# A change to a kernel

A Trainium2 kernel in Tile for eight cores. Each change is traced through the code before it is run; then its result is given, and at the end why.

## The inputs

From the reference program:

~~~python
D_MODEL = 1024
BATCH = 1
SEQ = 512
DEPTH = 1
CHUNK = 64
N_META = 16
D_CONV = D_MODEL // 4
CONV_WIDTH = 31
N_Q_HEADS = 8
N_KV_HEADS = 2
HEAD_DIM = 64
D_ATTN = N_Q_HEADS * HEAD_DIM
D_KV = N_KV_HEADS * HEAD_DIM
WINDOW = 128
N_PREV_CHUNKS = WINDOW // CHUNK - 1
N_HGRN_HEADS = 4
HGRN_DIM = 64
D_HGRN = N_HGRN_HEADS * HGRN_DIM
D_MIX = D_CONV + D_ATTN + D_HGRN
IN_SPLITS = (2 * D_CONV, D_ATTN, D_KV, D_KV, D_HGRN, D_HGRN, D_HGRN, D_HGRN)
D_IN_PROJ = 2 * D_CONV + D_ATTN + 2 * D_KV + 4 * D_HGRN
N_GROUPS = 4
EXPERTS_PER_GROUP = 8
N_EXPERTS = N_GROUPS * EXPERTS_PER_GROUP
TOP_K = 2
D_EXPERT = D_MODEL // 4
EPS = 1e-6
kernel_name = "hymba_chunked_conv_swa_hgrn2_hmoe"
_drawn_inputs = setup_float32
def setup_float32(seed: int = 0) -> dict:
    key = jax.random.key(0)
    ks = jax.random.split(key, 24)
    def n(k, shape, scale):
        return scale * jax.random.normal(k, shape, jnp.float32)
    return {
        "x": n(ks[0], (BATCH, SEQ, D_MODEL), 1.0),
        "meta_tokens": n(ks[1], (N_META, D_MODEL), 1.0),
        "mix_norm": 1.0 + n(ks[2], (DEPTH, D_MODEL), 0.02),
        "w_in": n(ks[3], (DEPTH, D_MODEL, D_IN_PROJ), D_MODEL ** -0.5),
        "conv_dw_w": n(ks[4], (DEPTH, CONV_WIDTH, D_CONV), CONV_WIDTH ** -0.5),
        "conv_dw_b": n(ks[5], (DEPTH, D_CONV), 0.02),
        "conv_ln_g": 1.0 + n(ks[6], (DEPTH, D_CONV), 0.02),
        "conv_ln_b": n(ks[7], (DEPTH, D_CONV), 0.02),
        "attn_sinks": n(ks[8], (DEPTH, N_Q_HEADS), 0.5),
        "hgrn_lb_logits": n(ks[9], (DEPTH, D_HGRN), 0.5),
        "hgrn_norm_g": 1.0 + n(ks[10], (DEPTH, D_HGRN), 0.02),
        "w_out": n(ks[11], (DEPTH, D_MIX, D_MODEL), D_MIX ** -0.5),
        "ffn_norm": 1.0 + n(ks[12], (DEPTH, D_MODEL), 0.02),
        "w_router_group": n(ks[13], (DEPTH, D_MODEL, N_GROUPS), D_MODEL ** -0.5),
        "b_router_group": n(ks[14], (DEPTH, N_GROUPS), 0.01),
        "w_router_expert": n(ks[15], (DEPTH, D_MODEL, N_EXPERTS), D_MODEL ** -0.5),
        "b_router_expert": n(ks[16], (DEPTH, N_EXPERTS), 0.01),
        "w_exp_gate": n(ks[17], (DEPTH, N_EXPERTS, D_MODEL, D_EXPERT), D_MODEL ** -0.5),
        "w_exp_up": n(ks[18], (DEPTH, N_EXPERTS, D_MODEL, D_EXPERT), D_MODEL ** -0.5),
        "w_exp_down": n(ks[19], (DEPTH, N_EXPERTS, D_EXPERT, D_MODEL), D_EXPERT ** -0.5),
        "final_norm": 1.0 + n(ks[20], (D_MODEL,), 0.02),
    }
def setup_float32(seed=0):
    import zlib
    import numpy as np
    out = dict(_drawn_inputs(seed))
    spreads = {}
    factors = {'conv_ln_g': 9.369,
     'conv_ln_b': 3.949,
     'attn_sinks': 15.319,
     'hgrn_norm_g': 11.845,
     'b_router_group': 11.442,
     'b_router_expert': 12.745,
     'final_norm': 8.67,
     'ffn_norm': 2.673}
    for name, (base, spread) in spreads.items():
        noise = np.random.default_rng([zlib.crc32(name.encode()), seed]).standard_normal(out[name].shape)
        drawn = base * np.exp(spread * noise) if base else spread * noise
        out[name] = __import__('jax').numpy.asarray(drawn.astype(out[name].dtype))
    for name, factor in factors.items():
        out[name] = (out[name] * factor).astype(out[name].dtype)
    return out
def setup_inputs():
    return {k: jnp.asarray(v).astype(jnp.bfloat16) for k, v in setup_float32(0).items()}
~~~

## The kernel

This version passes the check below. Parts that the changes do not touch are left out, as marked.

~~~python
import numpy as np
import ml_dtypes
import concourse.tile as tile
import concourse.bass as bass
# ... lines 5 to 10 stand in the diff
AF = mybir.ActivationFunctionType
AX = mybir.AxisListType
G8 = [list(range(8))]
EPS = 1e-6
C = 96
# ... lines 16 to 18 left out
def _consts():
    bf = ml_dtypes.bfloat16
    r = np.arange(128)
    ident = np.eye(128)
    iota1 = np.tile(np.arange(1, C + 1)[None], (128, 1))
    lt = (r[:, None] < r[None, :])
    i4 = np.tile(np.eye(32), (4, 1))
# ... lines 26 to 31 left out
    dist = np.full((128, 4, 208), 1.0e9, np.float32)
    for j in range(4):
        for rr in range(128):
            qc = 2 * j + rr // 64
            qpos = 16 + 128 * j + rr
            kk = 128 * j - 64 + np.arange(192)
# ... lines 38 to 53 left out
def kernel(tc, ins, outs):
# ... lines 55 to 61 left out
    V, S, P, T = nc.vector, nc.scalar, nc.gpsimd, nc.tensor
# ... lines 63 to 65 left out
    with tc.sbuf_pool(name="sb", bufs=1) as sb, tc.psum_pool(name="ps", bufs=1) as pp:
        shared = {"X": "s1", "fin_": "s1", "xTb": "s1", "part": "s2", "whi": "s2", "XgT": "s3", "xt": "s3", "Yg": "s4", "wt": "s4", "Z0": "s5", "wlo": "s5",
                  "tg": "s6", "dist": "s6", "sgl": "s7", "sm": "s7", "jk": "s9", "sqj": "s9"}
        def st(shape, dt, name):
            return sb.tile(shape, dt, name=name, tag=shared.get(name, name))
        def pb(name, n=512, dt=F32):
            return pp.tile([128, n], dt, name=name, tag="b", bufs=4)
        def ph(name):
            return pp.tile([128, 2, 512], F32, name=name, tag="h", bufs=2)
        pid = nc.sync.partition_id()
# ... lines 76 to 78 left out
        D_ = nc.sync.dma_start
# ... lines 80 to 83 left out
        S.dma_start(out=xt[0:16, 4, :], in_=ins["meta_tokens"][:, :])
        NCB = 128 * 3 + 32 + C + 64
        cb = st([128, NCB], BF, "cb")
        D_(out=cb[:], in_=cb_d[:, :])
        ident, lt, pqb, i4 = cb[:, 0:128], cb[:, 128:256], cb[:, 256:384], cb[:, 384:416]
# ... lines 89 to 91 left out
        D_(out=gm8[:], in_=ins["mix_norm"][0, :].rearrange("(k p) -> k p", p=128))
        gf8 = st([8, 128], BF, "gf8")
        D_(out=gf8[:], in_=ins["ffn_norm"][0, :].rearrange("(k p) -> k p", p=128))
        w_in = ins["w_in"]
        wt = st([128, 8, 480], BF, "wt")
# ... lines 97 to 108 left out
        cwn = st([8, 4, 32], BF, "cwn")
        V.memset(cwn[:], 0.0)
        cdw = ins["conv_dw_w"]
        D_(out=cwn[0:7], in_=cdw[0, 0:28, bass.ds(pid * 32, 32)].rearrange("(m j) c -> m j c", j=4))
        D_(out=cwn[7:8, 0:3, :], in_=cdw[0, 28:31, bass.ds(pid * 32, 32)].rearrange("(m j) c -> m j c", m=1))
        masks = st([128, 6, 128], U8, "masks")
        D_(out=masks[:], in_=mask_d[:, :].rearrange("p (l t) -> p l t", l=6))
        dist = st([128, 4, 208], F32, "dist")
        D_(out=dist[:], in_=dist_d[:, :].rearrange("p (j t) -> p j t", j=4))
        oh8 = st([128, 8], F32, "oh8")
        D_(out=oh8[:], in_=eye_d[bass.ds(pid, 1), :].to_broadcast([128, 8]))
        slope = st([128, 1], F32, "slope")
        D_(out=slope[:], in_=slope_d[bass.ds(pid, 1), :].to_broadcast([128, 1]))
        sink_b = st([128, 1], BF, "sink_b")
        D_(out=sink_b[:], in_=ins["attn_sinks"][0:1, bass.ds(pid, 1)].to_broadcast([128, 1]))
        ngb = st([128, 32], BF, "ngb")
        D_(out=ngb[:], in_=ins["hgrn_norm_g"][0:1, bass.ds(pid * 32, 32)].to_broadcast([128, 32]))
        cvb = st([64, 3, 256], BF, "cvb")
        D_(out=cvb[:, 0, :], in_=ins["conv_dw_b"][0:1, :].to_broadcast([64, 256]))
        D_(out=cvb[:, 1, :], in_=ins["conv_ln_g"][0:1, :].to_broadcast([64, 256]))
        D_(out=cvb[:, 2, :], in_=ins["conv_ln_b"][0:1, :].to_broadcast([64, 256]))
        wo = st([128, 8, 1024], BF, "wo")
        w_out = ins["w_out"]
        D_(out=wo[:, 0:2, :], in_=w_out[0, 0:256, :].rearrange("(k p) n -> p k n", p=128))
# ... lines 133 to 136 left out
        wgu = st([128, 4, 8, 512], BF, "wgu")
        wdn = st([128, 4, 2, 1024], BF, "wdn")
        def load_expert(g, after=None):
            if after is not None:
                P.tensor_copy(wgu[0:1, g, 0, 0:1], after)
                P.tensor_copy(wgu[0:1, g, 0, 256:257], after)
                P.tensor_copy(wdn[0:1, g, 0, 0:1], after)
            D_(out=wgu[:, g, :, 0:256], in_=ins["w_exp_gate"][0, bass.ds(pid + 8 * g, 1), :, :].rearrange("e (k p) f -> p (e k) f", p=128))
            D_(out=wgu[:, g, :, 256:512], in_=ins["w_exp_up"][0, bass.ds(pid + 8 * g, 1), :, :].rearrange("e (k p) f -> p (e k) f", p=128))
            D_(out=wdn[:, g], in_=ins["w_exp_down"][0, bass.ds(pid + 8 * g, 1), :, :].rearrange("e (k p) f -> p (e k) f", p=128))
        load_expert(0)
        x_own = st([128, 2, 256], BF, "x_own")
        gffn = st([128, 256], BF, "gffn")
        gfin = st([128, 256], BF, "gfin")
        wr = st([128, 8, 36], BF, "wr")
        D_(out=wr[:, :, 0:4], in_=ins["w_router_group"][0].rearrange("(k p) e -> p k e", p=128))
        D_(out=wr[:, :, 4:36], in_=ins["w_router_expert"][0].rearrange("(k p) e -> p k e", p=128))
        for q in range(4):
            cs = slice(256 * q, 256 * q + 256)
            D_(out=x_own[32 * q:32 * q + 32, :, :], in_=x[0, bass.ds(pid * 64, 64), cs].rearrange("(j t) f -> t j f", j=2))
            D_(out=gffn[32 * q:32 * q + 32, :], in_=ins["ffn_norm"][0:1, cs].to_broadcast([32, 256]))
            D_(out=gfin[32 * q:32 * q + 32, :], in_=ins["final_norm"][cs].rearrange("(o d) -> o d", o=1).to_broadcast([32, 256]))
        rb_b = st([64, 36], BF, "rb_b")
        D_(out=rb_b[:, 0:4], in_=ins["b_router_group"][0:1, :].to_broadcast([64, 4]))
        D_(out=rb_b[:, 4:36], in_=ins["b_router_expert"][0:1, :].to_broadcast([64, 32]))
        load_expert(1)
        ones_b = st([128, 128], BF, "ones_b")
        V.memset(ones_b[:], 1.0)
# ... lines 165 to 168 left out
        warm = st([128, 512], BF, "warm")
# ... lines 170 to 173 left out
        ATh = st([128, 4, 128], BF, "ATh")
        ATl = st([128, 4, 128], BF, "ATl")
        P.memset(ATh[:], 0.0)
        P.memset(ATl[:], 0.0)
        D = st([128, 4, 32], F32, "D")
        P.memset(D[:], 0.0)
        EMh = st([128, 512], BF, "EMh")
# ... lines 181 to 199 stand in the diff
        P.tensor_copy(pqf[:], pqb)
        xTb = st([128, 8, 528], BF, "xTb")
        gmp = pb("gmp", 8, BF)
        T.transpose(gmp[:, 0:8], gm8[:], ident[0:8, 0:8])
        gmix = st([128, 8], F32, "gmix")
        V.tensor_copy(gmix[:], gmp[:, 0:8])
        sqj = st([128, 1024], BF, "sqj")
        for a in (0, 1, 2, 3, 4):
            M = 128 if a < 4 else 16
            c0 = 16 + 128 * a if a < 4 else 0
            xp = pb("xp", 1024, BF)
            for k in range(8):
# ... lines 212 to 228 stand in the diff
        rsH = st([128, 272], F32, "rsH")
        S.activation(rsH[0:64, :], rsp[0:64, 0, 0:272], AF.Copy, scale=0.5)
        S.activation(rsH[64:128, 0:16], rsp[64:128, 0, 0:16], AF.Copy, scale=0.5)
        S.activation(rsH[64:128, 16:272], rsp[64:128, 1, 0:256], AF.Copy, scale=0.5)
# ... lines 233 to 255 stand in the diff
        S.activation(tf[:], uf[:], AF.Tanh)
        f = st([128, 272], F32, "f")
        V.tensor_scalar(f[:], tf[:], 0.5, 0.5, ALU.mult, ALU.add)
        kk = st([128, 272], F32, "kk")
        V.tensor_scalar(kk[:], tf[:], -0.5, 0.5, ALU.mult, ALU.add)
        uq = st([128, 256], F32, "uq")
        V.tensor_mul(uq[:], pq_[:, 16:272], rsH[:, 16:272])
        tq = st([128, 256], F32, "tq")
# ... lines 264 to 269 stand in the diff
            nb = 256 // (2 * m)
            fv = Fs[m].rearrange("p (n h) -> p n h", h=2)
            Fn = st([128, nb], F32, "F%d" % m)
# ... lines 273 to 295 stand in the diff
                hs = slice(64 * H, 64 * H + 64)
                for b2 in range(2):
                    for i in range(4):
                        c = b2 * 128 + i * 32
                        T.matmul(pl[32 * i:32 * i + 32, H, b2 * 32:b2 * 32 + 32], kt[hs, c:c + 32], qt[hs, c:c + 32], start=True, stop=True, tile_position=(64 * H, 32 * i))
            return lambda: V.copy_predicated(D[:].rearrange("p (h b) t -> p h (b t)", h=2), masks[:, li, :].rearrange("p (h t) -> p h t", h=2), pl[:, :, 0:64])
        def split(hi_, lo_, src):
            S.copy(hi_, src)
            V.tensor_sub(lo_, src, hi_)
# ... lines 305 to 313 left out
        while m <= 128:
            nb = 256 // (2 * m)
            if m <= 16:
                now = [small_level({1: 1, 2: 2, 4: 3, 8: 4, 16: 5}[m], K, Q)]
                if m == 16:
# ... lines 319 to 325 stand in the diff
                for H in range(2):
                    hs = slice(64 * H, 64 * H + 64)
# ... lines 328 to 337 left out
                def store(m=m, pl=pl):
                    if m == 32:
                        for i in (0, 2):
                            r_, c_ = slice(32 * i, 32 * i + 32), slice(32 * i + 32, 32 * i + 64)
# ... lines 342 to 353 left out
            fv = Fs[m].rearrange("p (n h) -> p n h", h=2)
            S.copy(vw(Qn)[:, :, 0, :], vw(Q)[:, :, 0, :])
            V.tensor_mul(vw(Qn)[:, :, 1, :], vw(Q)[:, :, 1, :], fv[:, :, 0:1].to_broadcast([128, nb, m]))
            V.tensor_mul(vw(Kn)[:, :, 0, :], vw(K)[:, :, 0, :], fv[:, :, 1:2].to_broadcast([128, nb, m]))
            P.tensor_copy(vw(Kn)[:, :, 1, :], vw(K)[:, :, 1, :])
            Q, K = Qn, Kn
            for fn in late:
# ... lines 361 to 366 stand in the diff
        T.matmul(pl[0:16, 1, 0:256], Km[64:128, :], Q[64:128, :], start=True, stop=True, tile_position=(64, 0))
        split(EMh[0:16, :].rearrange("p (h t) -> p h t", h=2), EMl[0:16, :].rearrange("p (h t) -> p h t", h=2), pl[0:16, :, 0:256])
        for fn in late:
            fn()
        pl = ph("pl256")
# ... lines 372 to 415 stand in the diff
        gg = st([128, 4, 32], F32, "gg")
        ug = st([128, 4, 32], F32, "ug")
        for a in (4, 0, 1, 2, 3):
            pv = pb("pv")
            M = 128 if a < 4 else 16
            c0 = 16 + a * 128 if a < 4 else 0
            for k in range(8):
                lv = xTb[:, k, c0:c0 + M]
                T.matmul(pv[0:M, 0:160], lv, whi[:, k, 192:352], start=(k == 0), stop=(k == 7), skip_group_check=True)
                if k < 7:
# ... lines 426 to 437 stand in the diff
        sm = st([128, 4, 208], F32, "sm")
        for j in range(4):
            sp = pb("sp", 208)
            lo_k = 0 if j == 0 else 128 * j - 64
            c0 = 64 if j == 0 else 0
            if j == 0:
                T.matmul(sp[:, 0:64], qa[:, 0:128], ka[:, 0:64], start=True, stop=True)
            T.matmul(sp[:, c0:192], qa[:, j * 128:(j + 1) * 128], ka[:, lo_k:128 * j + 128], start=True, stop=True)
            T.matmul(sp[:, 192:208], qa[:, j * 128:(j + 1) * 128], ka[:, 512:528], start=True, stop=True)
            V.scalar_tensor_tensor(sm[:, j, :], sp[:, 0:208], rst[:, j:j + 1], dist[:, j, :], ALU.mult, ALU.add)
# ... lines 448 to 454 stand in the diff
        esk = st([128, 4], F32, "esk")
        S.activation(esk[:], mx[:], AF.Exp, bias=sk[:])
        V.tensor_add(den[:], den[:], esk[:])
# ... lines 458 to 464 stand in the diff
            for h in range(2):
                for m in range(8):
                    lv = Hs[:, h, 4 * m + b:4 * m + b + 509:4]
# ... lines 468 to 490 stand in the diff
            T.matmul(po[0:64, sl], vb[:, j, :], pTs[:, sl], start=True, stop=False)
            if j > 0:
                T.matmul(po[0:64, sl], vb[:, j - 1, :], pTp[:, sl], start=False, stop=False)
# ... lines 494 to 503 stand in the diff
            ops = []
            def three(h_, l_, c_):
                ops.extend([(h_, ivh[:, c_, :]), (h_, ivl[:, c_, :]), (l_, ivh[:, c_, :])])
            three(ATh[:, tb, :], ATl[:, tb, :], tb)
# ... lines 508 to 523 left out
        V.tensor_tensor(yh[:], gg[:], oh[:, 0:256].rearrange("p (b e) -> p b e", b=4)[:, :, 0:32], ALU.mult)
        dbg("yh", yh[:].rearrange("p b e -> p (b e)"))
        yb = st([128, 4, 2, 32], BF, "yb")
        S.copy(yb[:, :, 0, :], yh[:])
        V.tensor_sub(yb[:, :, 1, :], yh[:], yb[:, :, 0, :])
        pyt = pb("pyt", 512, BF)
        for tb in range(4):
# ... lines 531 to 541 stand in the diff
        z = st([64, 256], F32, "z")
        V.tensor_add(z[:], crecv[:].rearrange("p r c -> p (r c)"), cvf[:, 0, :])
# ... lines 544 to 559 left out
        pct = pb("pct", 256, BF)
        for h_ in range(2):
            for k in range(2):
                T.transpose(pct[:, (h_ * 2 + k) * 64:(h_ * 2 + k + 1) * 64], zb[:, h_, k * 128:(k + 1) * 128], ident[0:64, 0:64])
        Yc = st([128, 4, 64], BF, "Yc")
        V.tensor_copy(Yc[:].rearrange("p c t -> p (c t)"), pct[:])
# ... lines 566 to 571 stand in the diff
        for i, (yt, kr) in enumerate(kts):
            for j in range(2):
                for q_ in range(4):
                    T.matmul(pw[32 * q_:32 * q_ + 32, j * 256:(j + 1) * 256], yt[:, 32 * j:32 * j + 32], wo[:, kr, q_ * 256:(q_ + 1) * 256],
                             start=(i == 0 and j == 0), stop=(i == 11), tile_position=(0, 32 * q_), skip_group_check=True)
# ... lines 577 to 579 left out
        jk = st([128, 256], F32, "jk")
# ... lines 581 to 595 left out
        T.transpose(gfp[:, 0:8], gf8[:], ident[0:8, 0:8])
# ... lines 597 to 599 left out
        wrf = st([128, 8, 36], F32, "wrf")
        wrl = st([128, 8, 36], BF, "wrl")
# ... lines 602 to 614 stand in the diff
            T.matmul(pS[32 * j:32 * j + 32, 2:3], pqf[:, 0:32], s2[:, j:j + 1], start=True, stop=True, tile_position=(0, 32 * j), skip_group_check=True)
        r2 = st([128, 3], F32, "r2")
        V.memset(r2[:], 1.0)
        V.tensor_scalar(r2[:, 0:2], pS[:, 0:2], 1.0 / 1024, EPS, ALU.mult, ALU.add)
        V.tensor_scalar(r2[0:64, 2:3], pS[0:64, 2:3], 1.0 / 1024, EPS, ALU.mult, ALU.add)
        P.tensor_tensor(r2[:], r2[:], negh[:, 0:3], ALU.pow)
# ... lines 621 to 639 stand in the diff
            for fb in range(2):
                for q_ in range(4):
                    T.matmul(prt[0:64, 0:36], xT[:, 2 * hl + fb, q_].rearrange("p j t -> p (j t)"), wr_[:, q_ * 2 + fb, :], start=(i == 0), stop=(i == 23))
                    i += 1
# ... lines 644 to 649 stand in the diff
        V.tensor_scalar(pen[:], lg[:, 0:4], gmx[:], -1.0e30, ALU.is_lt, ALU.mult)
        ngm = st([64, 1], F32, "ngm")
        V.tensor_scalar(ngm[:], gmx[:], -1.0, None, ALU.mult)
        eg = st([64, 4], F32, "eg")
        gs = st([64, 1], F32, "gs")
        S.activation(eg[:], lg[:, 0:4], AF.Exp, bias=ngm[:], accum_out=gs[:])
# ... lines 656 to 667 left out
        V.scalar_tensor_tensor(dn[:], e2[:], 1.0, gs[:], ALU.add, ALU.mult)
        V.reciprocal(dn[:], dn[:])
        ms2 = st([64, 32], F32, "ms2")
        V.tensor_scalar(ms2[:], le[:], top[:, 1:2], dn[:], ALU.is_ge, ALU.mult)
# ... lines 672 to 681 stand in the diff
        w = st([128, 16], F32, "w")
        V.tensor_reduce(w[:], wsel[:], AX.X, ALU.add)
        mk = st([128, 16], BF, "mk")
        V.tensor_scalar(mk[:], w[:], 0.0, None, ALU.is_gt)
        pc = pb("pc", 64)
        T.matmul(pc[:, 0:16], lt, mk[:], start=True, stop=False, skip_group_check=True)
# ... lines 688 to 694 left out
        NS = 4 * C
        sel = st([128, 4, NS], BF, "sel")
        XgT = st([128, 8, NS], BF, "XgT")
        cT = st([128, 3, 4, 128], BF, "cT")
        wsl = st([128, 3], F32, "wsl")
        Yg = st([128, 3, 1024], BF, "Yg")
        act = st([128, 4, 2, C], BF, "act")
        tg = st([128, 4, 2 * C], F32, "tg")
# ... lines 703 to 708 stand in the diff
        for gp in range(2):
            for a in range(4):
                for g in (2 * gp, 2 * gp + 1):
                    V.tensor_scalar(sel[:, a, g * C:(g + 1) * C], iota1, pos[:, a * 4 + g:a * 4 + g + 1], None, ALU.is_equal)
        for gp in range(2):
            for k in range(8):
                pg = pb("pg")
                for a in range(4):
                    lv = X[:, (k // 2) * 2 + a % 2, (a // 2) * 256 + (k % 2) * 128:(a // 2) * 256 + (k % 2) * 128 + 128]
# ... lines 718 to 747 stand in the diff
                T.matmul(pws[:, i:i + 1], sel[:, a, i * 128:(i + 1) * 128], wtb[:, a:a + 1], start=(a == 0), stop=(a == 3))
        V.tensor_copy(wsl[:], pws[:, 0:3])
        for i in range(3):
            pt = pb("pct2", 512, BF)
            for a in range(4):
                T.transpose(pt[:, a * 128:(a + 1) * 128], sel[:, a, i * 128:(i + 1) * 128], ident)
# ... lines 754 to 756 left out
        fin = [fin_[:, j] for j in range(2)]
        fo = [st([128, 256], BF, "fo%d" % j) for j in range(2)]
        h2_ = [st([128, 256], F32, "h2_%d" % j) for j in range(2)]
        with tc.collective(replica_groups=G8, shared_outs=[Z[0][:], Z[1][:], fin_[:]], sems=4) as cc:
            incs = []
            for j in range(2):
# ... lines 763 to 768 left out
                incs.append(cc.remote_dma_broadcast_einops(Z[j][:].rearrange("p a f -> p (a f)"), part[:, 2 * j:2 * j + 2, :].rearrange("p a f -> p (a f)"),
                                                           remote_sem=cc.sems[j], rearrange="R (S p) f -> S (R p) f"))
            incs2 = []
            for j in range(2):
                cc.wait_inc(cc.sems[j], incs[j], acquire=[Z[j][:]])
                pz = pb("pz", 256)
                for q_ in range(4):
                    for a2 in range(2):
                        T.matmul(pz[32 * q_:32 * q_ + 32, :], sa[:, a2, :], Z[j][:, a2, q_ * 256:(q_ + 1) * 256], start=(a2 == 0), stop=(a2 == 1), tile_position=(0, 32 * q_), skip_group_check=True)
# ... lines 778 to 787 stand in the diff
~~~

## The check

Each version is built for the chip and then run in the instruction-level simulator with its race detector on. The run must end, and the outputs must be finite and agree with the reference within bounds. A version can fail by a data race, a semaphore race, a deadlock, NaN or inf, wrong values, a read of memory that it has not written, or a refusal by the build. The simulator fills memory that was never written with NaN and refuses most reads of bytes that still belong to an earlier tile. Tile gives a tile its slot at its first write; tiles of one tag take their slots in the order in which the code first writes them, while other ready work may be reordered; a deadlock over slots is found when the kernel is built.

## Change 1, to the kernel above

~~~diff
--- before.py
+++ after.py
@@ -5,6 +5,7 @@
 from concourse import mybir
 BF = mybir.dt.bfloat16
 F32 = mybir.dt.float32
+F16 = mybir.dt.float16
 I32 = mybir.dt.int32
 U8 = mybir.dt.uint8
 ALU = mybir.AluOpType
@@ -181,19 +182,20 @@
         EMl = st([128, 512], BF, "EMl")
         P.memset(EMh[:], 0.0)
         P.memset(EMl[:], 0.0)
-        iv = st([128, 5, 64], F32, "iv")
         ivh = st([128, 5, 64], BF, "ivh")
         ivl = st([128, 5, 64], BF, "ivl")
         P.memset(ivh[:, 4, :], 0.0)
         P.memset(ivl[:, 4, :], 0.0)
-        vb = st([128, 5, 64], BF, "vb")
+        vb = st([128, 5, 64], F16, "vb")
         P.memset(vb[:, 4, :], 0.0)
-        pTp = st([128, 512], BF, "pTp")
+        pTp = st([128, 512], F16, "pTp")
         P.memset(pTp[:], 0.0)
-        pTm = st([128, 512], BF, "pTm")
+        pTm = st([128, 512], F16, "pTm")
         P.memset(pTm[:], 0.0)
         Hs = st([128, 2, 544], BF, "Hs")
         P.memset(Hs[:], 0.0)
+        identh = st([128, 128], F16, "identh")
+        V.tensor_copy(identh[:], ident)
         identf = st([128, 128], F32, "identf")
         V.tensor_copy(identf[:], ident)
         pqf = st([128, 128], F32, "pqf")
@@ -212,17 +214,29 @@
                 T.transpose(xp[:, k * M:(k + 1) * M], xt[0:M, a, k * 128:(k + 1) * 128], ident[0:M, 0:M])
             V.tensor_copy(xTb[:, :, c0:c0 + M], xp[:, 0:8 * M].rearrange("p (k t) -> p k t", k=8))
             S.activation(sqj[0:M], xt[0:M, a, :], AF.Square, accum_out=ss[0:M, a:a + 1])
-        whi = st([128, 8, 480], BF, "whi")
-        wlo = st([128, 8, 288], BF, "wlo")
+        whi = st([128, 8, 480], F16, "whi")
+        wlo = st([128, 8, 288], F16, "wlo")
         def scale_w(c0, c1, l1, eng):
             for k in range(8):
-                V.tensor_scalar(whi[:, k, c0:c1], wt[:, k, c0:c1], gmix[:, k:k + 1], None, ALU.mult)
+                if eng is V:
+                    V.tensor_scalar(whi[:, k, c0:c1], wt[:, k, c0:c1], gmix[:, k:k + 1], None, ALU.mult)
+                else:
+                    S.activation(whi[:, k, c0:c1], wt[:, k, c0:c1], AF.Copy, scale=gmix[:, k:k + 1])
             for k in range(8):
-                eng.scalar_tensor_tensor(wlo[:, k, c0:l1], wt[:, k, c0:l1], gmix[:, k:k + 1], whi[:, k, c0:l1], ALU.mult, ALU.subtract)
+                V.scalar_tensor_tensor(wlo[:, k, c0:l1], wt[:, k, c0:l1], gmix[:, k:k + 1], whi[:, k, c0:l1], ALU.mult, ALU.subtract)
         scale_w(0, 128, 128, V)
+        scale_w(128, 480, 288, S)
+        cwp = pb("cwp", 8, BF)
+        T.transpose(cwp[:, 0:8], cwn[:].rearrange("p j c -> p (j c)"), ident[0:8, 0:8])
+        cw = st([128, 8], F32, "cw")
+        V.tensor_copy(cw[:], cwp[:, 0:8])
+        cwd = st([128, 8, 32], BF, "cwd")
+        V.tensor_tensor(cwd[:], i4.unsqueeze(1).to_broadcast([128, 8, 32]), cw[:].unsqueeze(2).to_broadcast([128, 8, 32]), ALU.mult)
         V.tensor_scalar(ss[:], ss[:], 1.0 / 1024, EPS, ALU.mult, ALU.add)
         rst = st([128, 5], F32, "rst")
         P.tensor_tensor(rst[:], ss[:], negh[:], ALU.pow)
+        rsth = st([128, 5], F32, "rsth")
+        P.tensor_scalar(rsth[:], rst[:], 0.5, None, ALU.mult)
         rsp = ph("rsp")
         for (b, c0, a, n) in ((0, 0, 4, 16), (0, 16, 0, 128), (0, 144, 1, 128), (1, 0, 2, 128), (1, 128, 3, 128)):
             T.matmul(rsp[:, b, c0:c0 + n], rst[:, a:a + 1].to_broadcast([128, 128]), identf[:, 0:n], start=True, stop=True)
@@ -233,23 +247,22 @@
         rsF = st([128, 528], F32, "rsF")
         S.copy(rsF[64:128, 0:272], rsp[64:128, 0, 0:272])
         S.copy(rsF[64:128, 272:528], rsp[64:128, 1, 0:256])
-        scale_w(128, 480, 288, V)
-        def projH(pt, c0, c1, meta_dup, tok_only):
-            n = c1 - c0
+        def projH(specs):
             i = 0
             for w_ in (whi, wlo):
-                for k in range(8):
-                    for H in range(2):
-                        m0 = H == 0 and not tok_only
-                        T.matmul(pt[64 * H:64 * H + n, 0 if m0 else 16:272], w_[:, k, c0:c1], xTb[:, k, 0 if m0 else 16 + 256 * H:272 + 256 * H],
-                                 start=(i == 0), stop=(i == 15), tile_position=(0, 64 * H), skip_group_check=True)
-                    if meta_dup:
-                        T.matmul(pt[64:64 + n, 0:16], w_[:, k, c0:c1], xTb[:, k, 0:16], start=False, stop=(i == 15), tile_position=(0, 64), skip_group_check=True)
-                    i += 1
+                for (pt, c0, c1, meta_dup, tok_only) in specs:
+                    n = c1 - c0
+                    for k in range(8):
+                        first, last = (w_ is whi and k == 0), (w_ is wlo and k == 7)
+                        for H in range(2):
+                            m0 = H == 0 and not tok_only
+                            T.matmul(pt[64 * H:64 * H + n, 0 if m0 else 16:272], w_[:, k, c0:c1], xTb[:, k, 0 if m0 else 16 + 256 * H:272 + 256 * H],
+                                     start=first, stop=last, tile_position=(0, 64 * H), skip_group_check=True)
+                        if meta_dup:
+                            T.matmul(pt[64:64 + n, 0:16], w_[:, k, c0:c1], xTb[:, k, 0:16], start=False, stop=last, tile_position=(0, 64), skip_group_check=True)
         pf = pb("pf")
-        projH(pf, 64, 128, True, False)
         pq_ = pb("pq")
-        projH(pq_, 0, 64, False, True)
+        projH([(pf, 64, 128, True, False), (pq_, 0, 64, False, True)])
         uf = st([128, 272], F32, "uf")
         V.tensor_mul(uf[:], pf[:, 0:272], rsH[:])
         tf = st([128, 272], F32, "tf")
@@ -264,6 +277,13 @@
         S.activation(tq[:], uq[:], AF.Tanh)
         q = st([128, 256], F32, "q")
         V.scalar_tensor_tensor(q[:], tq[:], 1.0, uq[:], ALU.add, ALU.mult)
+        pC = pb("pC")
+        projH([(pC, 128, 192, False, False)])
+        uC = st([128, 272], F32, "uC")
+        tC = st([128, 272], F32, "tC")
+        for H in range(2):
+            c0 = 0 if H == 0 else 16
+            V.tensor_mul(uC[64 * H:64 * H + 64, c0:], pC[64 * H:64 * H + 64, c0:272], rsH[64 * H:64 * H + 64, c0:])
         Fs = {1: f[:, 16:272]}
         m = 1
         while m < 256:
@@ -273,23 +293,6 @@
             P.tensor_mul(Fn[:], fv[:, :, 0], fv[:, :, 1])
             Fs[2 * m] = Fn[:]
             m *= 2
-        Km = st([128, 16], F32, "Km")
-        P.tensor_copy(Km[:], kk[:, 0:16])
-        Fm = f[:, 0:16]
-        m = 1
-        while m < 16:
-            nb = 16 // (2 * m)
-            kv = Km[:].rearrange("p (n h m) -> p n h m", h=2, m=m)
-            fv = Fm.rearrange("p (n h) -> p n h", h=2)
-            P.tensor_mul(kv[:, :, 0, :], kv[:, :, 0, :], fv[:, :, 1:2].to_broadcast([128, nb, m]))
-            if m < 8:
-                Fn = st([128, nb], F32, "Fm%d" % m)
-                P.tensor_mul(Fn[:], fv[:, :, 0], fv[:, :, 1])
-                Fm = Fn[:]
-            m *= 2
-        Fsh = st([128, 1], F32, "Fsh")
-        P.tensor_copy(Fsh[64:128, :], Fs[256][0:64, :])
-        P.tensor_scalar(Km[64:128, :], Km[64:128, :], Fsh[64:128, :], None, ALU.mult)
         def small_level(li, kt, qt):
             pl = ph("pl")
             for H in range(2):
@@ -319,7 +322,8 @@
                     def diag():
                         for i in range(4):
                             bl = slice(32 * i, 32 * i + 32)
-                            split(ATh[bl, :, bl], ATl[bl, :, bl], D[bl, :, :])
+                            S.copy(ATh[bl, :, bl], D[bl, :, :])
+                            P.tensor_sub(ATl[bl, :, bl], D[bl, :, :], ATh[bl, :, bl])
                     now.append(diag)
             else:
                 pl = ph("pl")
@@ -361,6 +365,23 @@
                 fn()
             late = now
             m *= 2
+        Km = st([128, 16], F32, "Km")
+        P.tensor_copy(Km[:], kk[:, 0:16])
+        Fm = f[:, 0:16]
+        m = 1
+        while m < 16:
+            nb = 16 // (2 * m)
+            kv = Km[:].rearrange("p (n h m) -> p n h m", h=2, m=m)
+            fv = Fm.rearrange("p (n h) -> p n h", h=2)
+            P.tensor_mul(kv[:, :, 0, :], kv[:, :, 0, :], fv[:, :, 1:2].to_broadcast([128, nb, m]))
+            if m < 8:
+                Fn = st([128, nb], F32, "Fm%d" % m)
+                P.tensor_mul(Fn[:], fv[:, :, 0], fv[:, :, 1])
+                Fm = Fn[:]
+            m *= 2
+        Fsh = st([128, 1], F32, "Fsh")
+        P.tensor_copy(Fsh[64:128, :], Fs[256][0:64, :])
+        P.tensor_scalar(Km[64:128, :], Km[64:128, :], Fsh[64:128, :], None, ALU.mult)
         V.tensor_copy(K2[64:128, :], K[0:64, :])
         pl = ph("plm")
         T.matmul(pl[0:16, 0, 0:256], Km[0:64, :], Q[0:64, :], start=True, stop=True, tile_position=(0, 0))
@@ -372,44 +393,37 @@
         for sb_ in range(2):
             T.matmul(pl[:, sb_, 0:256], K2[64:128, sb_ * 128:sb_ * 128 + 128], Q[64:128, :], start=True, stop=True, tile_position=(64, 0))
         split(E256[0][:], E256[1][:], pl[:, :, 0:256])
-        cwp = pb("cwp", 8, BF)
-        T.transpose(cwp[:, 0:8], cwn[:].rearrange("p j c -> p (j c)"), ident[0:8, 0:8])
-        cw = st([128, 8], F32, "cw")
-        V.tensor_copy(cw[:], cwp[:, 0:8])
-        cwd = st([128, 8, 32], BF, "cwd")
-        for m in range(8):
-            V.tensor_scalar(cwd[:, m, :], i4, cw[:, m:m + 1], None, ALU.mult)
-        pC = pb("pC")
-        projH(pC, 128, 192, False, False)
-        uC = st([128, 272], F32, "uC")
-        tC = st([128, 272], F32, "tC")
+        crecv = st([64, 8, 32], F32, "crecv")
+        Ya = st([128, 4, 64], F16, "Ya")
+        Yh = st([128, 4, 64], BF, "Yh")
+        mixers = tc.collective(replica_groups=G8, shared_outs=[crecv[:], Ya[:], Yh[:]], sems=3)
+        cc = mixers.__enter__()
         hC = st([128, 272], F32, "hC")
         chl = st([128, 2, 272], BF, "chl")
         for H in range(2):
             c0 = 0 if H == 0 else 16
-            V.tensor_mul(uC[64 * H:64 * H + 64, c0:], pC[64 * H:64 * H + 64, c0:272], rsH[64 * H:64 * H + 64, c0:])
             rows = slice(64 * H + 32, 64 * H + 64)
             S.activation(tC[rows, c0:], uC[64 * H:64 * H + 32, c0:], AF.Tanh)
             V.scalar_tensor_tensor(hC[rows, c0:], tC[rows, c0:], 1.0, uC[rows, c0:], ALU.add, ALU.mult)
             S.copy(chl[rows, 0, c0:], hC[rows, c0:])
             V.tensor_sub(chl[rows, 1, c0:], hC[rows, c0:], chl[rows, 0, c0:])
             for j in range(4):
-                eng = P if j == 3 else V
+                cp = (V.tensor_copy, V.tensor_copy, P.tensor_copy, S.copy)[j]
                 d0 = (14 if H == 0 else 286) - j
-                eng.tensor_copy(Hs[32 * j:32 * j + 32, :, d0:d0 + 272 - c0], chl[rows, :, c0:])
+                cp(Hs[32 * j:32 * j + 32, :, d0:d0 + 272 - c0], chl[rows, :, c0:])
         sk = st([128, 1], F32, "sk")
         V.tensor_copy(sk[:], sink_b[:])
         sink8 = st([128, 1], F32, "sink8")
         V.tensor_scalar(sink8[:], sk[:], 8.0, None, ALU.mult)
-        V.tensor_scalar(dist[:], dist[:], slope[:], None, ALU.mult)
+        S.activation(dist[:], dist[:], AF.Copy, scale=slope[:])
         pA = pb("pA")
         pAm = pb("pAm", 64)
         for k in range(8):
             T.matmul(pA[:], whi[:, k, 352:480], xTb[:, k, 16:528], start=(k == 0), stop=(k == 7))
         for k in range(8):
             T.matmul(pAm[:, 0:16], whi[:, k, 352:480], xTb[:, k, 0:16], start=(k == 0), stop=(k == 7))
-        qa = st([64, 512], BF, "qa")
-        ka = st([64, 528], BF, "ka")
+        qa = st([64, 512], F16, "qa")
+        ka = st([64, 528], F16, "ka")
         S.copy(qa[:], pA[0:64, :])
         V.tensor_mul(ka[:, 0:512], pA[64:128, :], rsF[64:128, 16:528])
         V.tensor_mul(ka[:, 512:528], pAm[64:128, 0:16], rsF[64:128, 0:16])
@@ -426,12 +440,11 @@
                     T.matmul(pv[0:M, 0:96], lv, wlo[:, k, 192:288], start=False, stop=False, skip_group_check=True)
                 if k == 6:
                     T.matmul(pv[0:M, 0:96], xTb[:, 7, c0:c0 + M], wlo[:, 7, 192:288], start=False, stop=False, skip_group_check=True)
-            V.tensor_scalar(iv[0:M, a, :], pv[0:M, 0:64], rst[0:M, a:a + 1], None, ALU.mult)
             S.activation(ivh[0:M, a, :], pv[0:M, 0:64], AF.Copy, scale=rst[0:M, a:a + 1])
-            P.tensor_sub(ivl[0:M, a, :], iv[0:M, a, :], ivh[0:M, a, :])
+            V.scalar_tensor_tensor(ivl[0:M, a, :], pv[0:M, 0:64], rst[0:M, a:a + 1], ivh[0:M, a, :], ALU.mult, ALU.subtract)
             S.activation(vb[0:M, a, :], pv[0:M, 96:160], AF.Copy, scale=rst[0:M, a:a + 1])
             if a < 4:
-                V.tensor_scalar(ug[:, a, :], pv[:, 64:96], rst[:, a:a + 1], 0.5, ALU.mult, ALU.mult)
+                S.activation(ug[:, a, :], pv[:, 64:96], AF.Copy, scale=rsth[:, a:a + 1])
         S.activation(gg[:], ug[:], AF.Tanh)
         V.scalar_tensor_tensor(gg[:], gg[:], 1.0, ug[:], ALU.add, ALU.mult)
         V.tensor_tensor(gg[:], gg[:], ngb[:].unsqueeze(1).to_broadcast([128, 4, 32]), ALU.mult)
@@ -448,7 +461,7 @@
         mx = st([128, 4], F32, "mx")
         V.tensor_reduce(mx[:], sm[:], AX.X, ALU.max)
         V.tensor_scalar(mx[:], mx[:], sink8[:], -0.125, ALU.max, ALU.mult)
-        pr = st([128, 4, 208], BF, "pr")
+        pr = st([128, 4, 208], F16, "pr")
         den = st([128, 4], F32, "den")
         for j in range(4):
             S.activation(pr[:, j, :], sm[:, j, :], AF.Exp, bias=mx[:, j:j + 1], scale=0.125, accum_out=den[:, j:j + 1])
@@ -458,7 +471,10 @@
         rden = st([128, 4], F32, "rden")
         V.reciprocal(rden[:], den[:])
         for j in range(4):
-            V.tensor_scalar(pr[:, j, :], pr[:, j, :], rden[:, j:j + 1], None, ALU.mult)
+            if j < 2:
+                V.tensor_scalar(pr[:, j, :], pr[:, j, :], rden[:, j:j + 1], None, ALU.mult)
+            else:
+                S.activation(pr[:, j, :], pr[:, j, :], AF.Copy, scale=rden[:, j:j + 1])
         pcv = pb("pcv")
         for b in range(4):
             i = 0
@@ -468,23 +484,20 @@
                     T.matmul(pcv[:, b * 32:b * 32 + 32], lv, cwd[:, m, :], start=(i == 0), stop=(i == 15))
                     i += 1
         csend = st([128, 4, 32], F32, "csend")
-        V.tensor_copy(csend[:].rearrange("p b c -> p (b c)"), pcv[:, 0:128])
-        crecv = st([64, 8, 32], F32, "crecv")
-        with tc.collective(replica_groups=G8, shared_outs=[crecv[:]], sems=1) as cc:
-            inc = cc.remote_dma_broadcast_einops(crecv[:], csend[:], remote_sem=cc.sems[0], rearrange="R (S p) b c -> S (p b) R c", sizes=dict(b=4))
-            cc.wait_inc(cc.sems[0], inc, acquire=[crecv[:]])
-        pT = pb("pT", 512, BF)
-        pT2 = pb("pT2", 512, BF)
-        pTs = st([128, 512], BF, "pTs")
+        S.copy(csend[:].rearrange("p b c -> p (b c)"), pcv[:, 0:128])
+        inc_c = cc.remote_dma_broadcast_einops(crecv[:], csend[:], remote_sem=cc.sems[0], rearrange="R (S p) b c -> S (b p) R c", sizes=dict(b=4))
+        pT = pb("pT", 512, F16)
+        pT2 = pb("pT2", 512, F16)
+        pTs = st([128, 512], F16, "pTs")
         for j in range(4):
-            T.transpose(pT[:, j * 128:(j + 1) * 128], pr[:, j, 64:192], ident)
+            T.transpose(pT[:, j * 128:(j + 1) * 128], pr[:, j, 64:192], identh)
             if j > 0:
-                T.transpose(pT2[64:128, j * 128:(j + 1) * 128], pr[:, j, 0:64], ident, tile_position=(0, 64))
-            T.transpose(pT2[0:16, j * 128:(j + 1) * 128], pr[:, j, 192:208], ident, tile_position=(0, 0))
+                T.transpose(pT2[64:128, j * 128:(j + 1) * 128], pr[:, j, 0:64], identh, tile_position=(0, 64))
+            T.transpose(pT2[0:16, j * 128:(j + 1) * 128], pr[:, j, 192:208], identh, tile_position=(0, 0))
         S.copy(pTs[:], pT[:])
         V.tensor_copy(pTp[64:128, 128:512], pT2[64:128, 128:512])
         V.tensor_copy(pTm[0:16, :], pT2[0:16, :])
-        asend = st([64, 512], BF, "asend")
+        asend = st([64, 512], F16, "asend")
         po = pb("po")
         for j in range(4):
             sl = slice(j * 128, (j + 1) * 128)
@@ -494,10 +507,7 @@
             T.matmul(po[0:64, sl], vb[:, 4, :], pTm[:, sl], start=False, stop=True)
         S.copy(asend[:], po[0:64, :])
         dbg("asend", asend[:])
-        Ya = st([128, 4, 64], BF, "Ya")
-        with tc.collective(replica_groups=G8, shared_outs=[Ya[:]], sems=1) as cc:
-            inc = cc.remote_dma_broadcast_einops(Ya[:], asend[:], remote_sem=cc.sems[0], rearrange="R (c p) (S t) -> S (R p) c t", sizes=dict(c=4, t=64))
-            cc.wait_inc(cc.sems[0], inc, acquire=[Ya[:]])
+        inc_a = cc.remote_dma_broadcast_einops(Ya[:], asend[:], remote_sem=cc.sems[1], rearrange="R (c p) (S t) -> S (R p) c t", sizes=dict(c=4, t=64))
         oh = pb("oh")
         for tb in range(4):
             sl = slice(tb * 64, tb * 64 + 64)
@@ -531,11 +541,8 @@
             T.transpose(pyt[0:64, tb * 128:(tb + 1) * 128], yb[:, tb].rearrange("p h e -> p (h e)"), ident)
         hsend = st([64, 512], BF, "hsend")
         V.tensor_copy(hsend[:], pyt[0:64, :])
-        Yh = st([128, 4, 64], BF, "Yh")
-        with tc.collective(replica_groups=G8, shared_outs=[Yh[:]], sems=1) as cc:
-            inc = cc.remote_dma_broadcast_einops(Yh[:], hsend[:], remote_sem=cc.sems[0], rearrange="R (c p) (S t) -> S (R p) c t", sizes=dict(c=4, t=64))
-            cc.wait_inc(cc.sems[0], inc, acquire=[Yh[:]])
-        load_expert(2, Yh[0:1, 0, 0:1])
+        inc_h = cc.remote_dma_broadcast_einops(Yh[:], hsend[:], remote_sem=cc.sems[2], rearrange="R (c p) (S t) -> S (R p) c t", sizes=dict(c=4, t=64))
+        cc.wait_inc(cc.sems[0], inc_c, acquire=[crecv[:]])
         cvf = st([64, 3, 256], F32, "cvf")
         S.copy(cvf[:, 0, :], cvb[:, 0, :])
         S.activation(cvf[:, 1:3, :], cvb[:, 1:3, :], AF.Copy, scale=0.5)
@@ -566,6 +573,10 @@
         dbg("Yc", Yc[:].rearrange("p c t -> p (c t)"))
         dbg("Yh", Yh[:].rearrange("p c t -> p (c t)"))
         dbg("Ya", Ya[:].rearrange("p c t -> p (c t)"))
+        cc.wait_inc(cc.sems[1], inc_a, acquire=[Ya[:]])
+        cc.wait_inc(cc.sems[2], inc_h, acquire=[Yh[:]])
+        mixers.__exit__(None, None, None)
+        load_expert(2, Yh[0:1, 0, 0:1])
         pw = pb("pw")
         kts = [(Yc[:, 0], 0), (Yc[:, 1], 1), (Yc[:, 2], 0), (Yc[:, 3], 1)] + [(Ya[:, c], 2 + c) for c in range(4)] + \
               [(Yh[:, 0], 6), (Yh[:, 1], 7), (Yh[:, 2], 6), (Yh[:, 3], 7)]
@@ -602,13 +613,25 @@
         V.tensor_tensor(wrf[:], wr[:], gfc[:].unsqueeze(2).to_broadcast([128, 8, 36]), ALU.mult)
         V.tensor_copy(wrh[:], wrf[:])
         V.tensor_sub(wrl[:], wrf[:], wrh[:])
+        X = st([128, 8, 512], BF, "X")
+        cw8 = st([128, 4, 32], BF, "cw8")
+        dispatch = tc.collective(replica_groups=G8, shared_outs=[X[:], cw8[:]], sems=2)
+        cc = dispatch.__enter__()
         hh = st([128, 2, 256], BF, "hh")
         hl_ = st([128, 2, 256], BF, "hl_")
         S.copy(hh[:], h[:])
         V.tensor_sub(hl_[:], h[:], hh[:])
+        xT = st([128, 4, 4, 2, 32], BF, "xT")
         s2 = st([128, 2], F32, "s2")
-        for j in range(2):
-            S.activation(jk[:], h[:, j, :], AF.Square, accum_out=s2[:, j:j + 1])
+        for hl, src in ((0, hh), (1, hl_)):
+            xtp = pb("xtp", 512, BF)
+            for fb in range(2):
+                for j in range(2):
+                    T.transpose(xtp[:, (fb * 2 + j) * 128:(fb * 2 + j + 1) * 128], src[:, j, fb * 128:(fb + 1) * 128], ident)
+            for fb in range(2):
+                (S.copy if fb == 0 else V.tensor_copy)(xT[:, 2 * hl + fb].rearrange("p q j t -> p j q t"),
+                                                       xtp[:, fb * 256:(fb + 1) * 256].rearrange("p (j q t) -> p j q t", j=2, q=4))
+            S.activation(jk[:], h[:, hl, :], AF.Square, accum_out=s2[:, hl:hl + 1])
         pS = pb("pS", 64)
         T.matmul(pS[:, 0:2], pqf[:], s2[:], start=True, stop=True)
         for j in range(2):
@@ -621,19 +644,7 @@
         xs = st([128, 2, 256], BF, "xs")
         for j in range(2):
             V.scalar_tensor_tensor(xs[:, j, :], h[:, j, :], r2[:, j:j + 1], gffn[:], ALU.mult, ALU.mult)
-        X = st([128, 8, 512], BF, "X")
-        with tc.collective(replica_groups=G8, shared_outs=[X[:]], sems=1) as cc:
-            inc = cc.remote_dma_broadcast_einops(X[:], xs[:].rearrange("p j f -> p (j f)"), remote_sem=cc.sems[0], repeat="R (x p) f -> S (R p) x f", sizes=dict(x=8))
-            cc.wait_inc(cc.sems[0], inc, acquire=[X[:]])
-        xT = st([128, 4, 4, 2, 32], BF, "xT")
-        for hl, src in ((0, hh), (1, hl_)):
-            xtp = pb("xtp", 512, BF)
-            for fb in range(2):
-                for j in range(2):
-                    T.transpose(xtp[:, (fb * 2 + j) * 128:(fb * 2 + j + 1) * 128], src[:, j, fb * 128:(fb + 1) * 128], ident)
-            for fb in range(2):
-                (S.copy if fb == 0 else V.tensor_copy)(xT[:, 2 * hl + fb].rearrange("p q j t -> p j q t"),
-                                                       xtp[:, fb * 256:(fb + 1) * 256].rearrange("p (j q t) -> p j q t", j=2, q=4))
+        inc_x = cc.remote_dma_broadcast_einops(X[:], xs[:].rearrange("p j f -> p (j f)"), remote_sem=cc.sems[0], repeat="R (x p) f -> S (R p) x f", sizes=dict(x=8))
         prt = pb("prt", 64)
         i = 0
         for hl, wr_ in ((0, wrh), (0, wrl), (1, wrh)):
@@ -644,6 +655,9 @@
         lg = st([64, 36], F32, "lg")
         V.scalar_tensor_tensor(lg[:], prt[0:64, 0:36], r2[0:64, 2:3], rb_b[:], ALU.mult, ALU.add)
         dbg("lg", lg[:])
+        wps2 = ph("wps2")
+        for i in range(8):
+            T.matmul(wps2[:, 0, :], ones_b[:], warm[:], start=True, stop=True)
         gmx = st([64, 1], F32, "gmx")
         V.tensor_reduce(gmx[:], lg[:, 0:4], AX.X, ALU.max)
         pen = st([64, 4], F32, "pen")
@@ -672,10 +686,10 @@
         cs_ = st([64, 32], BF, "cs_")
         V.tensor_mul(cs_[:], ee[:], ms2[:])
         dbg("comb", ee[:])
-        cw8 = st([128, 4, 32], BF, "cw8")
-        with tc.collective(replica_groups=G8, shared_outs=[cw8[:]], sems=1) as cc:
-            inc = cc.remote_dma_broadcast_einops(cw8[:], cs_[:], remote_sem=cc.sems[0], repeat="R (a p) f -> S (R p) a f", sizes=dict(a=4))
-            cc.wait_inc(cc.sems[0], inc, acquire=[cw8[:]])
+        inc_w = cc.remote_dma_broadcast_einops(cw8[:], cs_[:], remote_sem=cc.sems[1], repeat="R (a p) f -> S (R p) a f", sizes=dict(a=4))
+        cc.wait_inc(cc.sems[0], inc_x, acquire=[X[:]])
+        cc.wait_inc(cc.sems[1], inc_w, acquire=[cw8[:]])
+        dispatch.__exit__(None, None, None)
         load_expert(3, cw8[0:1, 0, 0:1])
         wsel = st([128, 16, 8], F32, "wsel")
         V.tensor_tensor(wsel[:], cw8[:].rearrange("p a (g c) -> p (a g) c", g=4), oh8[:].unsqueeze(1).to_broadcast([128, 16, 8]), ALU.mult)
@@ -703,6 +717,7 @@
         sgl = st([128, 4, 2 * C], F32, "sgl")
         part = st([128, 4, 1024], BF, "part")
         flip = [0]
+        pys = {}
         def evac(out, in_):
             flip[0] ^= 1
             (V.tensor_copy if flip[0] else S.copy)(out, in_)
@@ -718,30 +733,25 @@
                     T.matmul(pg[:, 0:2 * C], lv, sel[:, a, gp * 2 * C:(gp + 1) * 2 * C], start=(a == 0), stop=(a == 3))
                 evac(XgT[:, k, gp * 2 * C:(gp + 1) * 2 * C], pg[:, 0:2 * C])
             for g in (2 * gp, 2 * gp + 1):
-                pgu = ph("pgu")
+                pgu = pb("pgu")
                 for ft in range(4):
                     for k in range(8):
-                        T.matmul(pgu[:, ft // 2, (ft % 2) * C:(ft % 2 + 1) * C], wgu[:, g, k, ft * 128:(ft + 1) * 128], XgT[:, k, g * C:(g + 1) * C], start=(k == 0), stop=(k == 7))
-                S.activation(tg[:, g], pgu[:, 0, 0:2 * C], AF.Tanh, scale=0.5)
-                V.scalar_tensor_tensor(sgl[:, g], tg[:, g], 1.0, pgu[:, 0, 0:2 * C], ALU.add, ALU.mult)
-                V.scalar_tensor_tensor(act[:, g].rearrange("p h s -> p (h s)"), sgl[:, g], 0.5, pgu[:, 1, 0:2 * C], ALU.mult, ALU.mult)
-                py = ph("py")
+                        T.matmul(pgu[:, ft * C:(ft + 1) * C], wgu[:, g, k, ft * 128:(ft + 1) * 128], XgT[:, k, g * C:(g + 1) * C], start=(k == 0), stop=(k == 7))
+                S.activation(tg[:, g], pgu[:, 0:2 * C], AF.Tanh, scale=0.5)
+                V.scalar_tensor_tensor(sgl[:, g], tg[:, g], 1.0, pgu[:, 0:2 * C], ALU.add, ALU.mult)
+                V.scalar_tensor_tensor(act[:, g].rearrange("p h s -> p (h s)"), sgl[:, g], 0.5, pgu[:, 2 * C:4 * C], ALU.mult, ALU.mult)
                 for n in range(2):
                     for h2 in range(2):
-                        T.matmul(py[0:C, n, :], act[:, g, h2, :], wdn[:, g, h2, n * 512:(n + 1) * 512], start=(h2 == 0), stop=(h2 == 1))
-                r0 = 0
-                while r0 < C:
-                    d = g * C + r0
-                    ln = min(C - r0, 128 - d % 128)
-                    for s0 in range(0, 1):
-                        pass
-                    lim = 128
-                    for st0 in (r0, d % 128):
-                        lim = min(lim, {0: 128, 32: 32, 64: 64, 96: 32}[st0])
-                    ln = min(ln, lim)
-                    for n in range(2):
-                        evac(Yg[d % 128:d % 128 + ln, d // 128, n * 512:(n + 1) * 512], py[r0:r0 + ln, n, :])
-                    r0 += ln
+                        for i in range(3):
+                            u = 3 * g + i
+                            if u % 4 == 0 and n == 0 and h2 == 0:
+                                pys[u // 4] = ph("py")
+                            c_ = 32 * (u % 4)
+                            T.matmul(pys[u // 4][c_:c_ + 32, n, :], act[:, g, h2, 32 * i:32 * i + 32], wdn[:, g, h2, n * 512:(n + 1) * 512],
+                                     start=(h2 == 0), stop=(h2 == 1), tile_position=(0, c_), skip_group_check=True)
+                if g > 0:
+                    V.tensor_copy(Yg[:, g - 1, 0:512], pys[g - 1][:, 0, :])
+                    S.copy(Yg[:, g - 1, 512:1024], pys[g - 1][:, 1, :])
         pws = pb("pws", 64)
         for i in range(3):
             for a in range(4):
@@ -778,10 +788,13 @@
                 V.tensor_add(h2_[j][:], pz[:], h[:, j, :])
                 r3 = rowscale([h2_[j][:]], "fin%d" % j, 1)
                 V.scalar_tensor_tensor(fo[j][:], h2_[j][:], r3[:], gfin[:], ALU.mult, ALU.mult)
-                incs2.append(cc.remote_dma_broadcast_einops(fin[j], fo[j][:], remote_sem=cc.sems[2 + j], repeat="R (x p) f -> S (R p) x f", sizes=dict(x=8)))
+                incs2.append(0)
+                for a2 in range(2):
+                    incs2[j] += cc.remote_dma_broadcast_einops(fin[j].rearrange("p (a q) f -> p a q f", a=2)[:, a2], fo[j][:].rearrange("(q a p) f -> a q p f", q=4, a=2)[a2],
+                                                               remote_sem=cc.sems[2 + j], repeat="R q p f -> S (R p) q f")
             for j in range(2):
                 cc.wait_inc(cc.sems[2 + j], incs2[j], acquire=[fin[j]])
-                for r in range(8):
-                    (nc.sync if r % 2 == 0 else nc.scalar).dma_start(
-                        out=outs[0][0][64 * r + 32 * j:64 * r + 32 * j + 32, :].rearrange("(a p) (q f) -> p q a f", a=2, q=4),
-                        in_=fin[j][16 * r:16 * r + 16].rearrange("p (q a) f -> p q a f", a=2))
+                for a2 in range(2):
+                    (nc.sync if a2 == 0 else nc.scalar).dma_start(
+                        out=outs[0][0].rearrange("(r j a p) f -> j a r p f", j=2, a=2, p=16)[j, a2],
+                        in_=fin[j].rearrange("(r p) (a q) f -> a r p (q f)", r=8, a=2)[a2])
~~~

### Trace

1. The hunks in order:
 - `F16` is added. `iv` is dropped. `vb`, `pTp`, `pTm`, `whi`, `wlo`, `qa`, `ka`, `pr`, `pTs`, `asend`, `Ya` become F16, and `identh` is new.
 - `scale_w` may use ScalarE, and both calls now come early. `cwp`/`cw`/`cwd` move up, with `cwd` as one broadcast multiply. `rsth` is new.
 - `projH` takes a list. `pC` and `uC` move up.
 - The `Km` block moves after the level loop. `diag` uses S and P.
 - One collective `mixers` (3 semaphores) replaces three. `Hs` copies, `dist`, `ug`, `ivl` and half of the `pr` scaling change engine.
 - The `crecv` broadcast pattern changes from `S (p b) R c` to `S (b p) R c`.
 - Waits for `crecv`, `Ya`, `Yh` move later, and so does `load_expert(2)`.
 - One collective `dispatch` (2 semaphores) holds X and cw8. `xT` is built earlier. `wps2` is added.
 - `pgu` becomes one bank of tag "b". `py` becomes three packed tiles `pys` of tag "h".
 - The last broadcast and store use an (a q) layout.

2. Are the F16 operands written under their names, and legal? `identh` is copied from `ident` before use. The transposes go F16 `pr` to F16 `pT`, the same dtype, as the PSUM page of the Trainium skill asks of a transpose output. `whi` (F16) meets `xTb` (BF), and `Ya` (F16) meets `wo` (BF), both 2-byte operands; the Trainium skill does not say that two 2-byte formats may not meet. Weights near 1/32 and residuals near 1e-5 stay finite in fp16. No printed line refuses these.

3. Does the list form of `projH` keep the accumulation right? Trip whi, pf, k=0: H=0 starts on partitions 0..63, columns 0..271; H=1 starts on 64..127, columns 16..271; then the meta matmul writes columns 0..15 there with start=False onto cleared bits, so it overwrites. Middle trip whi, pq, k=3 goes to another tile and bank. Last trip wlo, k=7 sets stop. Interleaving pf and pq touches separate banks. `wlo` columns 0..127 are written by the first `scale_w` call, and 128..287 by the second, before `pC` reads 128..191. Closed.

4. Moved reads. `cwn` is loaded before `cwp`. `Km` reads `kk`, `f` and `Fs[256]`, all produced earlier; its first reader, the `plm` matmul, comes after. `uC[64:128, 0:16]` stays unwritten, and the later reads take `c0:` with c0=16. `rsth` follows `rst`. `ivl` now reads `pv` (PSUM), `ivh` (SBUF) on VectorE, one PSUM tensor input. `diag`'s P.tensor_sub touches SBUF only. Closed.

5. Semaphores. In `mixers` each of sems 0, 1, 2 has one broadcast and one wait with its own count: `inc_c`, `inc_a`, `inc_h`. `crecv` is first read by `V.tensor_add(z...)`, after `cc.wait_inc(cc.sems[0], inc_c, ...)`. `Ya` and `Yh` are read by the `pw` matmuls after waits 1 and 2. `load_expert(2, Yh...)` also follows. In `dispatch`, X and cw8 have sems 0 and 1; the first reads are after both waits. X shares tag s1 with `xTb`, whose last printed reads in the `pv` loop precede. The last collective sums two counts per `j` on sem 2+j and waits for the sum. No uncounted producer meets any of these waits.

6. The expert packing. For g=0, u=0,1,2 go to `pys[0]` at partitions 0, 32, 64. For g=1, u=3 fills partition 96 of `pys[0]`, and u=4,5 begin `pys[1]`; then `pys[0]` is evacuated. For g=2, u=6,7 finish `pys[1]`, and u=8 opens `pys[2]`, into the slot freed at g=1. For g=3, u=9..11 finish `pys[2]`. Row 32u equals slot row 96g+32i, so Yg[:, u//4] is right. Starts in one bank are in different 32-partition quadrants, which the PSUM page treats as independent zero regions. `pgu` uses 4·96 = 384 of 512 columns. All three tiles are evacuated.

7. The last exchange. A row of `fo` is 32q+16a+p; the broadcast of half a2 lands at partition 16R+p, column block 4a+q. The store reads `(a q)`, giving token 64r+32j+16a+p and feature 256q+f. The two sides agree. The store view has two partition dims, r step 16 and p step 1, which together are one run of 128 partitions, so the DMA page's warning on later partition steps would bite only if they stayed separate.

8. The `crecv` pattern. Which token is row i, block b of `csend`? `lv = Hs[:, h, 4 * m + b:4 * m + b + 509:4]` takes 128 columns with step 4, so output row i in block b is token 4i+b. Check with tap 4m+j: copy j begins at column 14-j, so column 4m+4i+b holds sequence position t+tap-14, and tap 30 gives t+16, the token itself after 16 meta tokens. The line stands as context, unchanged.

9. Core S receives i = 16S+p, p in 0..15. The old `(p b)` put it in row 4p+b, which is token 64S+4p+b: natural order. The new `(b p)` puts it in row 16b+p. First trip p=0, b=0: row 0, token 0. Next p=1, b=0: row 1, token 4 instead of row 4. Middle p=8, b=2: row 40, token 34. Last p=15, b=3: row 63, token 63. Only a few rows keep their place.

10. Does a later line undo it? `z` adds `crecv` row by row. The `pct` transposes turn the 64 rows of `zb` into 64 columns, and `V.tensor_copy(Yc[:].rearrange("p c t -> p (c t)"), pct[:])` copies them straight; none of these is altered. Lines 544 to 559 are left out and belong to the unaltered code, which served the old order. `Ya` and `Yh` are filled by `S (R p) c t`, t in natural token order. The `pw` matmuls add `yt[:, 32 * j:32 * j + 32]` of Yc, Ya and Yh into the same rows. Column 1 of Yc is then token 4's convolution added to token 1's attention and HGRN. Nothing printed permutes back.

11. Size: conv_ln_g is scaled by 9.369 and conv_ln_b by 3.949, so the convolution branch is a large share of the mix, and the mixed result also feeds the router. Everything stays finite.

12. Weighing: steps 2 to 7 give no certain refusal, race or stall; the DMA views in step 7 are the remaining build risk. Step 9 holds on every schedule: 64 tokens per core receive other tokens' convolution output. The run is expected to end with finite but wrong outputs.

Verdict before the run: it gives wrong values (chance of passing: 4 in 100).

### Result

The version was refused by the build.

~~~text
AssertionError: an SBUF operand that walks partition rows in a dim other than its first is built with AP.rearrange_multi_partition, not passed as a plain AP: AP(tensor=Tile(name='fo0_1707', shape=VecI64([128, 256]), dtype=dt.bfloat16, base_partition=0, manual_sbuf_range=None, manual_base_name=None, donated_from=None), offset=0, ap=[[8192, 4], [256, 16], [1, 256]], const_val=None, runtime_checks=(), dep_tracking_offset=None)
~~~

## Trying a fix

The message refuses fo0: ap=[[8192, 4], [256, 16], [1, 256]] has rows of 256 elements, so q steps 32 rows and p steps one, two partition dimensions. That is `fo[j][:].rearrange("(q a p) f -> a q p f", q=4, a=2)[a2]`, added for the last broadcast. A repair must supply each send with a single partition run: rows 32q+16a to 32q+16a+15 into column block 4a+q, all counts summed. The store's `a r p (q f)` view of `fin[j]` repeats the slip with r and p; one transfer per r keeps the long `(q f)` rows. Separately, steps 8 to 10 found `S (b p) R c`, which puts token 4p+b in row 16b+p; restoring `(p b)` matches the unchanged stride-4 `lv`.

~~~diff
--- before.py
+++ after.py
@@ -486,5 +486,5 @@
         csend = st([128, 4, 32], F32, "csend")
         S.copy(csend[:].rearrange("p b c -> p (b c)"), pcv[:, 0:128])
-        inc_c = cc.remote_dma_broadcast_einops(crecv[:], csend[:], remote_sem=cc.sems[0], rearrange="R (S p) b c -> S (b p) R c", sizes=dict(b=4))
+        inc_c = cc.remote_dma_broadcast_einops(crecv[:], csend[:], remote_sem=cc.sems[0], rearrange="R (S p) b c -> S (p b) R c", sizes=dict(b=4))
         pT = pb("pT", 512, F16)
         pT2 = pb("pT2", 512, F16)
@@ -791,10 +791,11 @@
                 incs2.append(0)
                 for a2 in range(2):
-                    incs2[j] += cc.remote_dma_broadcast_einops(fin[j].rearrange("p (a q) f -> p a q f", a=2)[:, a2], fo[j][:].rearrange("(q a p) f -> a q p f", q=4, a=2)[a2],
-                                                               remote_sem=cc.sems[2 + j], repeat="R q p f -> S (R p) q f")
+                    for q_ in range(4):
+                        incs2[j] += cc.remote_dma_broadcast_einops(fin[j][:, 4 * a2 + q_, :], fo[j][32 * q_ + 16 * a2:32 * q_ + 16 * a2 + 16, :],
+                                                                   remote_sem=cc.sems[2 + j], repeat="R p f -> S (R p) f")
             for j in range(2):
                 cc.wait_inc(cc.sems[2 + j], incs2[j], acquire=[fin[j]])
-                for a2 in range(2):
-                    (nc.sync if a2 == 0 else nc.scalar).dma_start(
-                        out=outs[0][0].rearrange("(r j a p) f -> j a r p f", j=2, a=2, p=16)[j, a2],
-                        in_=fin[j].rearrange("(r p) (a q) f -> a r p (q f)", r=8, a=2)[a2])
+                for r in range(8):
+                    (nc.sync if r % 2 == 0 else nc.scalar).dma_start(
+                        out=outs[0][0][64 * r + 32 * j:64 * r + 32 * j + 32, :].rearrange("(a p) n -> p a n", a=2),
+                        in_=fin[j][16 * r:16 * r + 16].rearrange("p (a q) f -> p a (q f)", a=2))
~~~

Every patched SBUF view walks partitions in its first dimension only, and the send and store agree on column block 4a+q. Eight broadcasts per `j` write disjoint blocks, and the one wait takes their summed count. The restored `(p b)` order returns natural token order. The remaining risks are a limit on the number or shape of the 16-row broadcasts, and a later fault that the early refusal hid, such as mixed BF and F16 matmul operands. A pass is more likely than not. Chance of passing: 66 in 100.

The patched version passed the check.

The run confirms that the build accepts the patched version and its values agree; it was not run on a chip. The patch cures the fault for the check. It gives up the two-send and two-store form: eight sends and eight stores now serve each `j`, and `(b p)` is undone. No run tested the store hunk or the `crecv` hunk alone, so neither is proven necessary. One point of the try was not run, and one sentence goes too far. The message names only `fo0`, so no run shows whether the build would refuse the store's view. It is not so that each send must have a single partition run: the message names `AP.rearrange_multi_partition` for an operand that walks rows in a later dim, and the kernel before the change passed the whole `fo[j][:]`.

## Why change 1 failed

The deciding rule is the build's: a broadcast's SBUF operand with a second partition dimension may not be passed as a plain AP. The DMA page of the Trainium skill only warns of later partition steps in a DMA's SBUF access pattern, where the DGE takes the partition from dim 0 only. Before the change, whole `fo[j][:]` was passed and the pattern inside the call split it. For `crecv`, receiving order must match the token order of the `Hs` slices and of `Ya` and `Yh`.

On a chip. The build refuses this version, so no program exists and nothing reaches a chip.

The trace in hindsight. Step 7 went wrong. It wrote "A row of `fo` is 32q+16a+p" and checked only that sender and store agree on tokens and features; both of these hold. It applied the partition-step warning to the store view alone and never formed the source AP of the broadcast. Step 12 then saw only a "remaining build risk". Its "no certain refusal" for steps 2 to 7, its expected finite run and the verdict of wrong values were false, because the build refuses this operand with certainty. Its count of "64 tokens per core" is false too: rows 16b+p and 4p+b are the same where p = 5b, so rows 0, 21, 42 and 63 keep their own token and 60 of the 64 would change.

Steps 8 to 10 found a second fault, and the arithmetic of steps 8 and 9 holds: the core's row 16b+p would get the convolution of token 64S+4p+b beside natural-order `Ya` and `Yh`. No run showed it, since the build refused the version first. The patched version does not have it, because `(p b)` puts that token in row 4p+b again.

To carry over. When a broadcast's SBUF source is rearranged outside the call, write out its [step, count] list: if a dim after the first steps whole partition rows, as here with steps of 32 rows and one row, the build refuses it as a plain AP. Such an operand is built with `AP.rearrange_multi_partition`, split inside the call from the whole tile, or cut into several sends. Whether a view whose partition dims together cover one run is accepted was not tested. Do this for every operand of a changed exchange, not only the store.
